# A change to a kernel

A Trainium2 kernel in raw Bass. Each change is traced through the code before it is run; then its result is given, and at the end why.

## The inputs

From the reference program:

~~~python
D_MODEL = 1024
BATCH = 1
SEQ = 512
DEPTH = 1
DEC_BATCH = 8
DEC_SEQ = 8
PAST_LEN = 1024
PAGE_SIZE = 128
GLA_HEADS = 4
GLA_DK = 64
GLA_DV = 128
GLA_GATE_RANK = 16
GLA_TAU = 16.0
GLA_CHUNK = 64
NSA_HEADS = 8
NSA_KV_HEADS = 2
NSA_GROUP = NSA_HEADS // NSA_KV_HEADS
NSA_HD = 64
CMP_LEN = 32
CMP_STRIDE = 16
SEL_BLOCK = 64
N_SEL = 8
WINDOW = 512
NSA_QBLOCK = 128
N_EXPERTS = 32
TOP_K = 4
D_EXPERT = 1024
SWIGLU_LIMIT = 7.0
SWIGLU_ALPHA = 1.702
MOE_BLOCK = 128
RMS_EPS = 1e-6
NEG_INF = -1e30
FORCE_SCORE = 1e4
GLA_QK_WIDTH = GLA_HEADS * GLA_DK
GLA_WIDTH = GLA_HEADS * GLA_DV
NSA_WIDTH = NSA_HEADS * NSA_HD
NSA_KV_WIDTH = 2 * NSA_KV_HEADS * NSA_HD
IN_SPLITS = (GLA_QK_WIDTH, GLA_QK_WIDTH, GLA_WIDTH, GLA_WIDTH, GLA_GATE_RANK,
             NSA_WIDTH, NSA_KV_WIDTH, NSA_KV_WIDTH, NSA_KV_WIDTH, 3 * NSA_HEADS)
D_IN = sum(IN_SPLITS)
MIX_WIDTH = GLA_WIDTH + NSA_WIDTH
kernel_name = "hymba_gla_nsa_moe_adaln_step"
~~~

The reference program's inputs, by name, type and shape:

~~~text
x_prompt: float32 [1, 512, 1024]
x_sample: float32 [8, 8, 1024]
c_prompt: float32 [1, 1024]
c_sample: float32 [8, 1024]
cache_cmp: float32 [1, 80, 128, 2, 2, 64]
cache_sel: float32 [1, 80, 128, 2, 2, 64]
state_win: float32 [1, 8, 512, 2, 2, 64]
state_gla: float32 [1, 8, 4, 64, 128]
page_table: int32 [8, 8]
w_ada: float32 [1, 1024, 6144]
b_ada: float32 [1, 6144]
g_mix: float32 [1, 1024]
g_ffn: float32 [1, 1024]
w_in: float32 [1, 1024, 2856]
w_a2: float32 [1, 16, 256]
b_a: float32 [1, 256]
g_gla: float32 [1, 128]
phi_pe: float32 [1, 2, 32, 64]
phi_w: float32 [1, 2, 2048, 64]
w_out: float32 [1, 1024, 1024]
w_router: float32 [1, 1024, 32]
b_router: float32 [1, 32]
w_gate: float32 [1, 32, 1024, 1024]
b_gate: float32 [1, 32, 1024]
w_up: float32 [1, 32, 1024, 1024]
b_up: float32 [1, 32, 1024]
w_down: float32 [1, 32, 1024, 1024]
b_down: float32 [1, 32, 1024]
g_final: float32 [1024]
~~~

## The kernel

This version passes the check below. Parts that the changes do not touch are left out, as marked.

~~~python
from contextlib import ExitStack
import numpy as np
import concourse.bass as bass
from concourse import mybir
F32 = mybir.dt.float32
F32R = mybir.dt.float32r
BF16 = mybir.dt.bfloat16
I32 = mybir.dt.int32
U32 = mybir.dt.uint32
ALU = mybir.AluOpType
ACT = mybir.ActivationFunctionType
AX = mybir.AxisListType
P = 128
D = 1024
KT = D // P
SEQ = 512
NSEQ, TS = 8, 8
NTOK = SEQ + NSEQ * TS
TILES = [(t * P, P) for t in range(SEQ // P)] + [(SEQ, NSEQ * TS)]
NT = len(TILES)
ST = NT - 1
PAST, PAGE = 1024, 128
GH, DK, DV, GRANK, CHUNK = 4, 64, 128, 16, 64
KVH, GRP, HD = 2, 4, 64
# ... lines 25 to 32 left out
C_NQ = C_GA + GRANK
C_KC, C_KS, C_KW = C_NQ + 512, C_NQ + 768, C_NQ + 1024
# ... lines 35 to 38 left out
GAPS = 16
NCMP_P = SEQ // GAPS - 1
NCMP_S = PAST // GAPS - 1
# ... lines 42 to 44 left out
    cols, parts, at = {}, [], 0
# ... lines 46 to 81 left out
CONST_COLS, CONST_ARRAY, N_CONST_A, N_CONST_B = constants()
class Core:
    def __init__(self, nc, ctx, io):
        self.nc, self.ctx, self.io = nc, ctx, io
# ... lines 86 to 88 left out
        self.top = 0
        self.sems, self.carried = [], []
    def sem(self, name, carry=False):
        s = self.nc.alloc_semaphore(name=name)
        (self.carried if carry else self.sems).append(s)
        return s
# ... lines 95 to 100 left out
    def take(self, words):
        at = self.top
        self.top += (words + 7) // 8 * 8
        return self.arena[:, at:at + words]
    def const(self, name):
        at, n = CONST_COLS[name]
        return self.consts[:, at:at + n]
class Stack:
    def __init__(self, core, at, end, tensor=None):
        self.tensor, self.at, self.end = core.arena if tensor is None else tensor, at, end
    def take(self, words):
        at = self.at
        self.at += (words + 7) // 8 * 8
        assert self.at <= self.end, (self.at, self.end)
        return self.tensor[:, at:at + words]
# ... lines 116 to 123 left out
    shape = list(ap.shape)
    return ap.unsqueeze(dim).to_broadcast(shape[:dim] + [n] + shape[dim:])
def project(core):
    nc, io, ps = core.nc, core.io, core.psum
    mod, proj, x, consts = core.mod, core.proj, core.x, core.consts
    ident = core.const("ident")
    own = Stack(core, core.z0, ARENA)
# ... lines 131 to 153 left out
    s_const, s_c, s_x, s_b, s_g = (core.sem(n) for n in ("const_in", "c_in", "x_in", "b_ada_in", "g_mix_in"))
# ... lines 155 to 163 left out
    core.s_const = s_const
    core.mod_d = nc.dram_tensor("modulation", [9, 6 * D], F32).ap()
    s_modout = core.sem("mod_out")
    with nc.Block() as block:
# ... lines 168 to 235 left out
        def _(dve):
# ... lines 237 to 247 left out
            for who in range(2):
                rows = P if who == 0 else TILES[ST][1]
                bank = 4 if who == 0 else 0
                for n in range(4):
                    dve.wait_ge(s_exps, 4 * who + n + 1)
                    dst = ada[0:rows, 2 * who + n // 2, (n % 2) * 512:(n % 2) * 512 + 512]
# ... lines 254 to 349 left out
def gla(core):
    nc, io, ps = core.nc, core.io, core.psum
    proj, feat, mix = core.proj, core.feat, core.mix
    ident = core.const("ident")
    own = Stack(core, core.z0, core.z1)
# ... lines 355 to 370 left out
    maskp = core.const("gla_p").bitcast(I32)
    masks = core.const("gla_s").bitcast(I32)
    s_in, s_out = core.sem("gla_in"), core.sem("gla_out")
    s_zero, s_ft, s_fa, s_fd = (core.sem(n) for n in ("gla_zeroed", "feat_ps", "feat_by_act", "feat_by_dve"))
    s_z, s_zc, s_l, s_cum, s_e, s_df, s_ke = (core.sem(n) for n in ("gate_ps", "gate_copied", "softplus", "cum_ready", "decays", "to_end", "end_decay"))
    s_qk, s_kend, s_ktp, s_kt = (core.sem(n) for n in ("qk_decayed", "kend_ready", "kt_ps", "kt_ready"))
    s_atp, s_att, s_u, s_s, s_o = (core.sem(n) for n in ("att_ps", "att_ready", "upd_ps", "state_ready", "o_ps"))
    s_kb, s_ub, s_sb = (core.sem(n) for n in ("kb_ready", "updb_ps", "stateb_ready"))
    s_osb, s_ssq, s_r4, s_er, s_mix = (core.sem(n) for n in ("o_copied", "o_sumsq", "o_rstd", "r_exp", "gla_mixed"))
# ... lines 380 to 385 stand in the diff
        return feat[64 * h:64 * h + 64, QN + e:QN + GRP:2, t0:t0 + n], q[:, 2 * h:2 * h + 2, 0:n]
    with nc.Block() as block:
        @block.sync
        def _(sp):
            sp.dma_start(scan, io["consts"][:, N_CONST_A + N_CONST_B:]).then_inc(s_in, 16)
            sp.dma_start(wa2[0:GRANK, :], io["w_a2"].rearrange("a r n -> (a r) n")).then_inc(s_in, 16)
            with nc.allow_non_contiguous_dma(reason="256 biases, one per partition"):
                sp.dma_start(ba, io["b_a"].rearrange("a (j p) -> p (a j)", j=2)).then_inc(s_in, 16)
# ... lines 394 to 399 stand in the diff
            for o, c in ((6, C_KC), (7, C_KS)):
                sp.dma_start(io[f"out_{o}"].rearrange("a b t c h d -> (a b t) (c h d)"),
                             proj[0:64, ST, c:c + 256]).then_inc(core.s_kvout, 16)
            for b in range(NSEQ):
                sp.dma_start(io["out_8"][0, b, SEQ - TS:SEQ].rearrange("t c h d -> t (c h d)"),
                             proj[TS * b:TS * b + TS, ST, C_KW:C_KW + 256]).then_inc(core.s_kvout, 16)
# ... lines 406 to 411 stand in the diff
            sp.dma_start(io["out_9"].rearrange("a b (j e) d v -> (a e d) (b j) v", e=2),
                         ss.rearrange("p b j v -> p (b j) v")).then_inc(s_out, 16)
            sp.wait_ge(s_out, 32)
            sp.wait_ge(core.s_kvout, core.n_kvout)
        @block.gpsimd
        def _(pool):
# ... lines 418 to 423 stand in the diff
                pj = proj[0:n, t, :]
                srcs = [pj[:, c:c + P] for c in (C_NQ, C_NQ + P, C_NQ + 2 * P, C_NQ + 3 * P,
# ... lines 426 to 430 left out
                for i, src in enumerate(srcs):
                    last = pe.transpose(ps[:, base + i // 4, (i % 4) * P:(i % 4) * P + n], src, ident[0:n, 0:n])
                    if i in (3, 7):
                        last.then_inc(s_ft, 1)
                pe.transpose(ps[0:GRANK, base + 2, 2 * P:2 * P + n], pj[:, C_GA:C_GA + GRANK],
                             ident[0:n, 0:n]).then_inc(s_ft, 1)
            pe.wait_ge(s_fa, 4 * NT)
            pe.wait_ge(s_fd, 3 * NT)
            pe.wait_ge(s_in, 80)
# ... lines 440 to 494 left out
        def _(act):
# ... lines 496 to 518 left out
            for t, (t0, n) in enumerate(TILES):
# ... lines 520 to 525 left out
                link(act.activation(r4[0:n, 1, t, :], r4[0:n, 0, t, :], ACT.Ln, scale=1.0 / DV,
                                    bias=core.const("eps")[0:n, :]))
                act.activation(r4[0:n, 1, t, :], r4[0:n, 1, t, :], ACT.Exp, scale=-0.5).then_inc(s_r4, 1)
        @block.vector
        def _(dve):
# ... lines 531 to 605 left out
            for b in range(NSEQ):
                if b >= 2:
                    dve.wait_ge(s_ub, b - 1)
                dve.tensor_scalar(kb[0:64, b % 2, :], kt[0:64, ST, :], core.const("seq_of")[0:64, b:b + 1], None,
                                  ALU.mult).then_inc(s_kb, 1)
                if b == 0:
                    finish_tile(ST - 1)
                if b >= 1:
                    dve.wait_ge(s_ub, b)
                    state_step(ss[:, b - 1], ss[:, b - 1], (b - 1) % 2, 8 + b - 1).then_inc(s_sb, 1)
# ... lines 616 to 621 stand in the diff
    own = Stack(core, core.z0, core.z1)
    NB = NCMP_S
    core.kc = own.take((NSEQ + 1) * NB).rearrange("p (s n) -> p s n", n=NB)
# ... lines 625 to 773 stand in the diff
    core.table = top.take(64).bitcast(I32)
    core.sel = top.take(4 * PAST // PAGE * 256).rearrange("p (u k n) -> p u k n", u=4, k=PAST // PAGE)
    core.win = core.proj[:, 0:ST, 0:SEQ // P * 256].rearrange("p u (k n) -> p u k n", k=SEQ // P)
    core.s_table = core.sem("table2_in", carry=True)
    core.s_sel = [core.sem(f"sel_in{i}", carry=True) for i in range(4)]
    core.s_win = [core.sem(f"old_win_in{i}", carry=True) for i in range(4)]
def load_past(core, eng, b):
    cache = core.io["cache_sel"].rearrange("a n t c h d -> (a n) t (c h d)")
    old_win = core.io["state_win"].rearrange("a b (k p) c h d -> (a b) p k (c h d)", p=P)
    for k in range(PAST // PAGE):
        at = b * PAST // PAGE + k
        page = eng.value_load(core.table[0:1, at:at + 1], min_val=0, max_val=cache.shape[0] - 1)
        eng.dma_start(core.sel[:, b % 4, k, :], cache[bass.ds(page, 1), :, :].rearrange("n t c -> (n t) c")
                      ).then_inc(core.s_sel[b % 4], 16)
    eng.dma_start(core.win[:, b % 4, :, :], old_win[b]).then_inc(core.s_win[b % 4], 16)
def prompt_attention(core):
    nc, io, ps = core.nc, core.io, core.psum
    proj, feat, mix, ident, kc, vc = core.proj, core.feat, core.mix, core.const("ident"), core.kc, core.vc
    own = Stack(core, core.z_att, core.z1)
    core.gates = own.take(NT * 24).rearrange("p (t n) -> p t n", t=NT)
    core.identb = own.take(P // 2).bitcast(BF16)
    core.maskb = own.take((P + 256 + 8 + 8 * NCMP_P) // 2).bitcast(BF16)
    core.z_samp = own.at
# ... lines 797 to 808 left out
    s_zero, s_prep, s_ge = core.sem("kz_zeroed"), core.sem("prompt_prep"), core.sem("gates_exp")
    s_scw, s_scs, s_scc = core.sem("win_scores"), core.sem("sel_scores"), core.sem("cmp_scores")
    s_mx, s_p = core.sem("max_ready"), core.sem("probs_ready")
    s_pt, s_pta, s_ptd, s_o, s_ou = (core.sem(n) for n in ("pT_ps", "pT_by_act", "pT_by_dve", "po_ps", "po_used"))
# ... lines 813 to 815 left out
    with nc.Block() as block:
        @block.gpsimd
        def _(pool):
            for h in range(KVH):
                rows = slice(64 * (1 - h), 64 * (1 - h) + 64)
                pool.memset(kz[rows, :, h, :], 0.0).then_inc(s_zero, 1)
                pool.memset(kzc[rows, h * NCMP_P:(h + 1) * NCMP_P], 0.0).then_inc(s_zero, 1)
            pool.wait_ge(core.s_table, 16)
            load_past(core, pool, 1)
            load_past(core, pool, 3)
        @block.sync
        def _(sp):
            sp.dma_start(core.table[0:1, 0:NSEQ * PAST // PAGE],
                         core.io["page_table"].rearrange("b n -> (b n)").unsqueeze(0)).then_inc(core.s_table, 16)
            sp.wait_ge(core.s_table, 16)
            load_past(core, sp, 0)
            load_past(core, sp, 2)
        def move_pT(eng, k, copy):
            u, r = divmod(k, NR)
            nb = u // GRP + 1
# ... lines 836 to 841 left out
        def _(act):
            act.activation(gates[:, 0:ST, :], proj[:, 0:ST, C_NG:C_NG + 24], ACT.Exp, scale=-1.0)
            act.activation(gates[0:64, ST, :], proj[0:64, ST, C_NG:C_NG + 24], ACT.Exp, scale=-1.0).then_inc(s_ge, 1)
            def exps(u):
                nk = (u // GRP + 1) * P
                act.wait_ge(s_mx, u + 1)
                for h in range(KVH):
                    act.activation(pc[:, u % 2, h, :], ps[:, 4, h * NCMP_P:(h + 1) * NCMP_P], ACT.Exp, scale=SC,
                                   bias=mx[:, u % 2, h:h + 1], accum_out=su[:, u % 2, h:h + 1])
                for b in range(2):
                    for h in range(KVH):
                        last = act.activation(pp[:, u % 2, b, h, 0:nk], ps[:, 2 * b + h, 0:nk], ACT.Exp, scale=SC,
                                              bias=mx[:, u % 2, 2 + 2 * b + h:3 + 2 * b + h],
# ... lines 855 to 864 left out
        def _(dve):
            link = linker(dve, s_dve)
            dve.wait_ge(s_zero, 4)
            for h in range(KVH):
                rows = slice(64 * h, 64 * h + 64)
# ... lines 870 to 873 left out
            at = 0
# ... lines 875 to 978 left out
def sample_attention(core):
    nc, io, ps = core.nc, core.io, core.psum
    proj, feat, mix, ident, kc, vc = core.proj, core.feat, core.mix, core.const("ident"), core.kc, core.vc
    gates, identb, maskb = core.gates, core.identb, core.maskb
    own = Stack(core, core.z_samp, core.z1 - 4 * PAST // PAGE * 256 - 64)
# ... lines 984 to 1005 left out
    number = {x: n for n, x in enumerate(rounds)}
    s_zero, s_q, s_gd, s_gr = (core.sem(n) for n in ("qs_zeroed", "qs_ready", "gates_out", "gate_rows_in"))
    s_tr, s_ea, s_ed = core.sem("tr_ps"), core.sem("tr_by_act"), core.sem("tr_by_dve")
# ... lines 1009 to 1014 left out
    def evacuate(eng, n, copy):
        kind, i, r = rounds[n]
        src = ps[:, T0 + n % 3, :]
        eng.wait_ge(s_tr, n + 1)
        if kind == "p":
            rows = 64 if r == 2 else P
            nb = 3 if r == 2 else 4
            return copy(pT[0:rows, 4 * r:4 * r + nb, :], src[0:rows, 0:nb * P].rearrange("p (k n) -> p k n", n=P))
        s, q = divmod(r, 3)
        if q < 2:
            return copy(kTs[:, s, q * 512:(q + 1) * 512], src)
        return copy(kTw[:, s, :], src)
    def by_act(n):
        return n % 2 == 0
    with nc.Block() as block:
        @block.sync
        def _(sp):
            sp.dma_start(gate_d, gates[0:R, ST, :]).then_inc(s_gd, 16)
            sp.wait_ge(s_gd, 16)
            for b in range(NSEQ):
                sp.dma_start(grow[64 * (b % 2):64 * (b % 2) + 64, b // 2, :],
                             gate_d[TS * b:TS * b + TS, :].rearrange("t (q b) -> q t b", b=3)).then_inc(s_gr, 16)
            for b in range(4, NSEQ, 2):
                sp.wait_ge(s_pv, (b - 4) // 2 + 1)
                load_past(core, sp, b)
            for u in range(2):
                sp.wait_ge(s_rout[u], 64 * NU // 2)
            sp.dma_start(mix[0:R, ST, 512:1024].rearrange("p (q d) -> p q d", d=HD),
                         nsa_d.rearrange("h g b t d -> (b t) (h g) d")).then_inc(s_back, 16)
            sp.wait_ge(s_back, 16)
        @block.gpsimd
        def _(pool):
            pool.memset(qs, 0.0).then_inc(s_zero, 1)
            pool.memset(pc, 0.0).then_inc(s_zero, 1)
            for i in range(NU):
                pool.wait_ge(s_res, i + 1)
                for s in range(2):
                    for h in range(KVH):
                        pool.dma_start(nsa_d[h, :, 2 * i + s, :, :],
                                       res[64 * s + 32 * h:64 * s + 32 * h + 32, i % 2, h * HD:(h + 1) * HD]
                                       ).then_inc(s_rout[i % 2], 16)
                if 2 * i + 5 < NSEQ:
                    pool.wait_ge(s_pv, i + 1)
                    load_past(core, pool, 2 * i + 5)
        @block.scalar
        def _(act):
            def copy(o, s):
                return act.activation(o, s, ACT.Copy)
            def turn(ns):
                for n in ns:
                    if by_act(n):
                        evacuate(act, n, copy).then_inc(s_ea, 1)
# ... lines 1067 to 1085 left out
            def turn(ns):
                for n in ns:
                    if not by_act(n):
                        evacuate(dve, n, dve.tensor_copy).then_inc(s_ed, 1)
# ... lines 1090 to 1147 left out
        def _(pe):
# ... lines 1149 to 1152 left out
            def evacuated(n):
                pe.wait_ge(s_ea, sum(by_act(x) for x in range(n + 1)))
                pe.wait_ge(s_ed, sum(not by_act(x) for x in range(n + 1)))
            def keys(i):
                for r in range(6):
# ... lines 1158 to 1165 left out
                    for k in range(4):
                        src = sel[:, b % 4, 4 * q + k, 0:P] if q < 2 else win[:, b % 4, k, 0:P]
                        last = pe.transpose(ps[:, T0 + n % 3, k * P:(k + 1) * P], src, ident)
                    last.then_inc(s_tr, 1)
            def scores(i):
# ... lines 1171 to 1176 left out
                def rows(s, bank, a, b, rhs, stop):
# ... lines 1178 to 1191 left out
            def weights(i):
# ... lines 1193 to 1210 left out
                for s in range(2):
                    b, c = 2 * i + s, slice(64 * s, 64 * s + 64)
                    def group(br, terms):
                        for k, (w, v) in enumerate(terms):
                            last = pe.matmul(ps[c, O, br * P:(br + 1) * P], w, v, start=(k == 0), stop=(k == len(terms) - 1))
                        return last
# ... lines 1217 to 1234 left out
def output_and_router(core):
    nc, io, ps = core.nc, core.io, core.psum
    x, mix, ident = core.x, core.mix, core.const("ident")
    own = Stack(core, core.pf, core.z1)
    core.gate2 = own.take(2 * D).rearrange("p (w n) -> p w n", w=2)
    core.blocks = own.take(NSLOT + 5).bitcast(I32)
    core.z_moe = own.at
# ... lines 1242 to 1269 left out
    filler = own.take(BLK * 2).bitcast(I32).rearrange("p (c w) -> p c w", w=2)
    zero = upper.take(D)
    bparts = upper.take(3 * 3 * D // 2).bitcast(BF16).rearrange("p (a n) -> p a n", a=3)
    core.h2_d = nc.dram_tensor("h2_rows", [NTOK + BLK, D], F32).ap()
    core.ffn_d = nc.dram_tensor("ffn_rows", [NTOK + BLK, D], F32).ap()
    core.slot_d = nc.dram_tensor("slot_rows", [NSLOT * BLK, 2], I32).ap()
    core.bias_d = nc.dram_tensor("bias_parts", [NE, 3, 3 * D], BF16).ap()
    (s_w, s_wo, s_b, s_rt, s_exp, s_exps, s_exd, s_mt, s_mta, s_mtd, s_yp, s_res, s_rs, s_h, s_hd, s_hd1, s_htp, s_ht, s_lp,
     s_lg, s_nv, s_ew, s_ohr, s_rk, s_cnt, s_slot, s_blk, s_fill, s_bp, s_bo, s_wb, s_tok, s_zero, s_zo) = (core.sem(n) for n in (
         "g_ffn_in", "w_out_in", "biases_in", "router_in", "prompt_mod_in", "sample_mod_in", "scales_ready", "mixT_ps",
         "mixT_by_act", "mixT_by_dve", "y_ps", "residual", "rstd2_ready", "h2_ready", "h2_out0", "h2_out1", "h2T_ps",
# ... lines 1281 to 1293 stand in the diff
                         ).then_inc(s_exp, 16)
            sp.dma_start(gate2[:, 0, :], core.mod_d[0:1, 5 * D:6 * D].to_broadcast([P, D])).then_inc(s_exp, 16)
            sp.dma_start(gffn, io["g_ffn"].to_broadcast([P, D])).then_inc(s_w, 16)
            for s in range(NSEQ):
                rows = slice(TS * s, TS * s + TS)
                sp.dma_start(ex[rows, 1, :, :].rearrange("p v n -> p (v n)"),
                             core.mod_d[1 + s:2 + s, 2 * D:5 * D].to_broadcast([TS, 3 * D])).then_inc(s_exps, 16)
                sp.dma_start(gate2[rows, 1, :], core.mod_d[1 + s:2 + s, 5 * D:6 * D].to_broadcast([TS, D])
                             ).then_inc(s_exps, 16)
            for i, name in enumerate(("b_gate", "b_up", "b_down")):
                sp.dma_start(b32[0:NE, i * D:(i + 1) * D], io[name][0]).then_inc(s_b, 16)
            sp.wait_ge(s_zero, 1)
# ... lines 1306 to 1322 left out
        def _(pool):
            link = linker(pool, s_pool)
            pool.memset(zero, 0.0).then_inc(s_zero, 1)
# ... lines 1326 to 1341 left out
            for t, (t0, n) in enumerate(TILES):
                for j in range(TOPK):
                    pool.indirect_dma_start(core.slot_d, bass.IndirectOffsetOnAxis(ap=slot[0:n, t, j:j + 1].bitcast(U32), axis=0),
                                            pair[0:n, t, j, :].bitcast(I32), None).then_inc(s_scat, 16)
            pool.wait_ge(s_scat, 16 * NT * TOPK)
# ... lines 1347 to 1401 left out
        def _(act):
            link = linker(act, s_act)
            for t, (t0, n) in enumerate(TILES):
                act.wait_ge(s_mt, t + 1)
                act.activation(mixT[:, 0:4, t0:t0 + n], ps[:, 2 * (t % 2), 0:4 * n].rearrange("p (k n) -> p k n", k=4),
                               ACT.Copy).then_inc(s_mta, 1)
            for t, (t0, n) in enumerate(TILES):
                act.wait_ge(s_res, t + 1)
                link(act.activation(junk[0:n, :], x[0:n, t, :], ACT.Square, accum_out=stat[0:n, t:t + 1]))
                link(act.activation(stat[0:n, NT + t:NT + t + 1], stat[0:n, t:t + 1], ACT.Ln,
                                    scale=1.0 / D, bias=core.const("eps")[0:n, :]))
                act.activation(stat[0:n, NT + t:NT + t + 1], stat[0:n, NT + t:NT + t + 1], ACT.Exp,
                               scale=-0.5).then_inc(s_rs, 1)
                act.wait_ge(s_htp, t + 1)
                act.activation(h2T[:, :, 0:n].rearrange("p (a k) n -> p a k n", a=2),
                               ps[:, 0:2, 0:4 * n].rearrange("p a (k n) -> p a k n", k=4), ACT.Copy).then_inc(s_ht, 1)
                act.wait_ge(s_nv, t + 1)
                act.activation(wt[0:n, t, :], v8[0:n, t, 0:TOPK], ACT.Exp, bias=nv0[0:n, t:t + 1],
                               accum_out=wsum[0:n, t:t + 1]).then_inc(s_ew, 1)
        @block.vector
        def _(dve):
            link = linker(dve, s_dve)
            link(dve.memset(ones, 1.0))
            dve.tensor_copy(beforeb, core.const("before"))
            dve.tensor_copy(onesb, bcast(core.const("one")[:, 0], 1, P))
            dve.tensor_copy(pair.bitcast(I32)[:, :, :, 0], bcast(core.const("token"), 2, TOPK)).then_inc(s_wb, 1)
            def scales(who, rows):
                dve.wait_ge(s_exps if who else s_exp, 32 * NSEQ if who else 32)
                dve.scalar_tensor_tensor(ex[0:rows, who, 2, :], ex[0:rows, who, 2, :], 1.0, gffn[0:rows, :], ALU.add, ALU.mult
                                         ).then_inc(s_exd, 1)
            for t, (t0, n) in enumerate(TILES):
                dve.wait_ge(s_mt, t + 1)
# ... lines 1434 to 1439 stand in the diff
                dve.wait_ge(s_lp, t + 1)
                dve.tensor_tensor(lg[0:n, t, :], ps[0:n, 2 + t % 2, 0:NE], br[0:n, :], ALU.add).then_inc(s_lg, 1)
# ... lines 1442 to 1450 left out
                with nc.allow_low_precision(reason="sums of 0 and 1 that are 0 or 1"):
# ... lines 1452 to 1456 left out
            for t, (t0, n) in enumerate(TILES):
# ... lines 1458 to 1468 left out
                dve.tensor_tensor(x[0:n, t, :], x[0:n, t, :], hh, ALU.add).then_inc(s_res, 1)
# ... lines 1470 to 1474 left out
                dve.tensor_tensor(hh, hh, ex[0:n, who, 1, :], ALU.add).then_inc(s_h, 1)
# ... lines 1476 to 1491 left out
            dve.tensor_copy(core.blocks[one, :], ek[one, :]).then_inc(s_blk, 1)
# ... lines 1493 to 1506 left out
    core.moe = Stack(core, 0, words, core.named("expert_buffers", core.z_moe, words))
# ... lines 1508 to 1516 left out
def experts(core):
    nc, ps = core.nc, core.psum
    blocks = core.blocks
# ... lines 1520 to 1524 left out
    own = core.moe
    ident, one = own.take(P), own.take(1)
    w, s_w = core.w, core.s_w
    bias = own.take(3 * D // 2).bitcast(BF16).rearrange("p (m n) -> p m n", m=3)
# ... lines 1529 to 1547 left out
    def landed(j, prev):
        half = j // 2 + (0 if prev is None else 4)
        number = j if prev is None else first_of(prev) + j
        return w[:, half % LANDING, QK * (j % 2):QK * (j % 2 + 1)], half, number
    def used_blocks(eng, n=4):
        return [eng.value_load(blocks[0:1, NSLOT + i:NSLOT + i + 1], min_val=NTOK * TOPK // BLK - i, max_val=NSLOT - i)
                for i in range(n)]
    with nc.Block() as block:
        @block.sync
        def _(sp):
# ... lines 1558 to 1577 left out
            for dst, name in ((ident, "ident"), (one, "one")):
                at, n = CONST_COLS[name]
# ... lines 1580 to 1673 left out
            def turn(src, sem):
                v = src.rearrange("s (p k) -> s k p", k=KT)
                for kt in range(KT):
                    last = pe.transpose(ps[:, TB + kt // 4, (kt % 4) * P:(kt % 4 + 1) * P], v[:, kt, :], ident)
                last.then_inc(sem, 1)
# ... lines 1679 to 1781 left out
        def _(dve):
            nb, nb1, nb2, _ = used_blocks(dve)
            dve.memset(ones, 1.0).then_inc(s_ones, 1)
            def rest_part(j, prev):
                v, _, number = landed(j, prev)
# ... lines 1787 to 1818 left out
            def step(k, prev, last=False):
                at = first_of(prev)
# ... lines 1821 to 1838 left out
def combine(core):
    nc, io = core.nc, core.io
    x, gate2 = core.x, core.gate2
    own = Stack(core, core.z_moe, ARENA)
# ... lines 1843 to 1846 left out
    s_gf, s_one, s_x, s_rs, s_o, s_out, s_act, s_dve = (core.sem(n) for n in (
        "g_final_in", "stat_filled", "x_final", "rstd3_ready", "out_ready", "out_stored", "act_p8", "dve_p8"))
    s_f = [core.sem(f"sums_in{t}") for t in range(NT)]
    with nc.Block() as block:
        @block.sync
        def _(sp):
            for t, (t0, n) in enumerate(TILES):
                sp.dma_start(f[0:n, t, :], core.ffn_d[t0:t0 + n, :]).then_inc(s_f[t], 16)
                if t == 0:
                    sp.dma_start(gfin, io["g_final"].unsqueeze(0).to_broadcast([P, D])).then_inc(s_gf, 16)
            for t, (t0, n) in enumerate(TILES):
                sp.wait_ge(s_o, t + 1)
                dst = io["out_0"][0, t0:t0 + n, :] if t < ST else io["out_1"].rearrange("b t d -> (b t) d")
                sp.dma_start(dst, out[0:n, t, :]).then_inc(s_out, 16)
            sp.wait_ge(s_out, 16 * NT)
        @block.scalar
        def _(act):
            link = linker(act, s_act)
            for t, (t0, n) in enumerate(TILES):
                act.wait_ge(s_x, t + 1)
                if t == 0:
                    act.wait_ge(s_one, 1)
                last = act.activation(junk[0:n, t % 2, :], x[0:n, t, :], ACT.Square, accum_out=stat[0:n, t:t + 1])
                if t < NT - 1:
                    link(last)
            link(last)
            link(act.activation(stat[:, NT:2 * NT], stat[:, 0:NT], ACT.Ln, scale=1.0 / D, bias=core.const("eps")))
            act.activation(stat[:, NT:2 * NT], stat[:, NT:2 * NT], ACT.Exp, scale=-0.5).then_inc(s_rs, 1)
        @block.vector
        def _(dve):
            link = linker(dve, s_dve)
            dve.memset(stat, 1.0).then_inc(s_one, 1)
            def finish(t):
                n = TILES[t][1]
                dve.scalar_tensor_tensor(out[0:n, t, :], x[0:n, t, :], stat[0:n, NT + t:NT + t + 1], gfin[0:n, :],
                                         ALU.mult, ALU.mult).then_inc(s_o, 1)
            for t, (t0, n) in enumerate(TILES):
                dve.wait_ge(s_f[t], 16)
                link(dve.tensor_tensor(f[0:n, t, :], f[0:n, t, :], gate2[0:n, int(t == ST), :], ALU.mult))
                dve.tensor_tensor(x[0:n, t, :], x[0:n, t, :], f[0:n, t, :], ALU.add).then_inc(s_x, 1)
            dve.wait_ge(s_gf, 16)
            dve.wait_ge(s_rs, 1)
            for t in range(NT):
                finish(t)
STAGES = [project, gla, compress, prompt_attention, sample_attention, output_and_router, experts, combine]
INPUTS = ["x_prompt", "x_sample", "c_prompt", "c_sample", "cache_cmp", "cache_sel", "state_win", "state_gla",
          "page_table", "w_ada", "b_ada", "g_mix", "g_ffn", "w_in", "w_a2", "b_a", "g_gla", "phi_pe", "phi_w", "w_out",
          "w_router", "b_router", "w_gate", "b_gate", "w_up", "b_up", "w_down", "b_down", "g_final"]
KV = (2, KVH, HD)
OUTPUTS = [(1, SEQ, D), (NSEQ, TS, D), (1, 1, SEQ) + KV, (1, 1, SEQ) + KV, (1, 1, SEQ) + KV, (1, 1, GH, DK, DV),
           (1, NSEQ, TS) + KV, (1, NSEQ, TS) + KV, (1, NSEQ, SEQ) + KV, (1, NSEQ, GH, DK, DV)]
ZONE = ARENA - 22464 - NT * D - NF * NTOK
def build(nc, io, stages=None):
    with ExitStack() as ctx:
# ... lines 1901 to 1906 stand in the diff
        core.proj = core.proj_flat.rearrange("p (t n) -> p t n", t=NT)
        core.z0, core.z1 = core.top, core.top + ZONE
        mixed = Stack(core, core.z1, ARENA)
        core.mix = mixed.take(NT * D).rearrange("p (t d) -> p t d", t=NT)
        core.feat = mixed.take(NF * NTOK).rearrange("p (i n) -> p i n", i=NF)
# ... lines 1912 to 1914 left out
def kernel(**inputs):
# ... lines 1916 to 1918 left out
    arrays, io = {}, {}
    for name in INPUTS:
        a = np.ascontiguousarray(inputs[name])
        arrays["in_" + name] = a
        io[name] = nc.dram_tensor("in_" + name, a.shape, mybir.dt.from_np(a.dtype), kind="ExternalInput").ap()
    arrays["consts"] = CONST_ARRAY
    io["consts"] = nc.dram_tensor("consts", CONST_ARRAY.shape, F32, kind="ExternalInput").ap()
    for i, shape in enumerate(OUTPUTS):
        io[f"out_{i}"] = nc.dram_tensor(f"out_{i}", shape, F32, kind="ExternalOutput").ap()
# ... lines 1928 to 1930 left out
~~~

## The check

Each version is built for the chip and then run in the instruction-level simulator with its race detector on. The run must end, and the outputs must be finite and agree with the reference within bounds. A version can fail by a data race, a semaphore race, a deadlock, NaN or inf, wrong values, a read of memory that it has not written, or a refusal by the build. The simulator fills memory that was never written with NaN and refuses most reads of bytes that still belong to an earlier tile.

## Change 1, to the kernel above

~~~diff
--- before.py
+++ after.py
@@ -380,6 +380,7 @@
     s_dve, s_act = core.sem("dve_p2"), core.sem("act_p2")
     core.s_kvout = core.sem("kv_stored")
     core.n_kvout = 0
+    page_buffers(core)
     BPB = 3
     def queries(bank, t0, n, h, e):
         q = ps[64 * e:64 * e + 64, bank, :].rearrange("p (i n) -> p i n", i=4)
@@ -394,6 +395,16 @@
             sp.dma_start(ggla, io["g_gla"].to_broadcast([P, DV])).then_inc(s_in, 16)
             sp.dma_start(ss, io["state_gla"].rearrange("a b (j e) d v -> (a e d) (b j) v", e=2)
                          .rearrange("p (b j) v -> p b j v", j=2)).then_inc(s_in, 16)
+            sp.dma_start(core.page_no[0:1, 0:2 * NTILE], io["page_table"].rearrange("b n -> (b n)").unsqueeze(0)
+                         ).then_inc(core.s_pageno, 16)
+            for h in range(KVH):
+                rows = slice(64 * h, 64 * h + 64)
+                for c in range(2):
+                    for u in range(2):
+                        sp.dma_start(core.phi[rows, c, :, 64 * u:64 * u + 64],
+                                     io["phi_w"][0, c, u * GAPS * HD:(u + 1) * GAPS * HD].rearrange("(l d) n -> d l n", d=HD)
+                                     ).then_inc(core.s_phi, 16)
+                sp.dma_start(core.pe_in[0:2 * CL, rows], io["phi_pe"].rearrange("a c l d -> (a c l) d")).then_inc(core.s_phi, 16)
             for o, c in ((2, C_KC), (3, C_KS), (4, C_KW)):
                 sp.dma_start(io[f"out_{o}"].rearrange("a b (t p) c h d -> p (a b t) (c h d)", p=P),
                              proj[:, 0:ST, c:c + 256]).then_inc(core.s_kvout, 16)
@@ -406,6 +417,9 @@
             sp.dma_start(io["out_8"][0, :, 0:SEQ - TS].rearrange("b t c h d -> b (t c h d)"),
                          io["state_win"][0, :, TS:SEQ].rearrange("b t c h d -> b (t c h d)")).then_inc(core.s_kvout, 16)
             core.n_kvout = 16 * (6 + NSEQ)
+            sp.wait_ge(core.s_pageno, 16)
+            for i, page in page_numbers(core, sp, 0, range(SLOTS // 2)):
+                load_page(core, sp, 0, i, page)
             sp.wait_ge(s_s, 1 + SEQ // CHUNK)
             sp.dma_start(io["out_5"].rearrange("a b (j e) d v -> (a b e d) j v", e=2), st[:, 0, :, :]).then_inc(s_out, 16)
             sp.wait_ge(s_sb, NSEQ)
@@ -418,6 +432,9 @@
             pool.memset(qd, 0.0).then_inc(s_zero, 1)
             pool.memset(att, 0.0).then_inc(s_zero, 1)
             pool.memset(qdb, 0.0).then_inc(s_zero, 1)
+            pool.wait_ge(core.s_pageno, 16)
+            for i, page in page_numbers(core, pool, 1, range(SLOTS // 2)):
+                load_page(core, pool, 1, i, page)
         @block.tensor
         def _(pe):
             for t, (t0, n) in enumerate(TILES):
@@ -616,6 +633,26 @@
             dve.wait_ge(s_ub, NSEQ)
             state_step(ss[:, NSEQ - 1], ss[:, NSEQ - 1], (NSEQ - 1) % 2, 8 + NSEQ - 1).then_inc(s_sb, 1)
             finish_tile(ST)
+CL = 2 * GAPS
+SLOTS = 8
+NTILE = NSEQ * PAST // (2 * PAGE)
+SUBS = PAST // GAPS
+def page_buffers(core):
+    own = Stack(core, 0, core.z_consts)
+    core.phi = own.take(2 * GAPS * P).rearrange("p (c l n) -> p c l n", c=2, l=GAPS)
+    early = own.take(SLOTS // 2 * 512).rearrange("p (u n) -> p u n", u=SLOTS // 2)
+    core.pages = [early[:, i, :] for i in range(SLOTS // 2)]
+    core.pe_in = own.take(P)
+    core.page_no = own.take(64).bitcast(I32)
+    core.s_phi, core.s_pageno = (core.sem(n, carry=True) for n in ("phi_in", "page_numbers_in"))
+    core.s_page = [[core.sem(f"page_in{i}_{u}", carry=True) for u in range(2)] for i in range(SLOTS)]
+def page_numbers(core, eng, u, tiles):
+    return [(i, eng.value_load(core.page_no[0:1, 2 * i + u:2 * i + u + 1], min_val=0, max_val=core.io["cache_cmp"].shape[1] - 1))
+            for i in tiles]
+def load_page(core, eng, u, i, page):
+    cache = core.io["cache_cmp"].rearrange("a n t c h d -> (a n) t (c h d)")
+    eng.dma_start(core.pages[i % SLOTS][:, 256 * u:256 * u + 256],
+                  cache[bass.ds(page, 1), :, :].rearrange("n t c -> (n t) c")).then_inc(core.s_page[i % SLOTS][u], 16)
 def compress(core):
     nc, io, ps = core.nc, core.io, core.psum
     proj, ident = core.proj, core.const("ident")
@@ -625,149 +662,158 @@
     core.vc = own.take((NSEQ + 1) * P).rearrange("p (s n) -> p s n", n=P)
     kc, vc = core.kc, core.vc
     core.z_att = own.at
-    CL = 2 * GAPS
-    phi = own.take(2 * CL * P).rearrange("p (c l n) -> p c l n", c=2, l=CL)
-    RING = 2 * PAST // PAGE
-    rows = own.take(RING * 256).rearrange("p (u n) -> p u n", u=RING)
-    kvT = own.take(2 * 2 * PAST).rearrange("p (c s n) -> p c s n", c=2, s=2)
-    pe_in, peb = own.take(P), own.take(2)
-    vT = own.take(2 * NB).rearrange("p (s n) -> p s n", n=NB)
-    table = own.take(64).bitcast(I32)
-    NPG = NSEQ * PAST // PAGE
-    NGRP = 1 + NSEQ // 2
-    NP0 = SEQ // PAGE // 2
-    PAIRS = [(0, 0, q) for q in range(NP0)] + [(g, s, q) for g in range(1, NGRP) for s in range(2)
-                                               for q in range(PAST // PAGE // 2)]
-    PPG = RING // 2
-    UPTO = [NP0 + PPG * g for g in range(NGRP)]
-    def group(g):
-        return (NSEQ, 1, NCMP_P) if g == 0 else (2 * g - 2, 2, NCMP_S)
-    def starts(i):
-        g = PAIRS[i][0]
-        return g if g > 0 and i == UPTO[g - 1] + 1 else None
-    s_in, s_zero, s_pt = (core.sem(n) for n in ("phi_in", "phi_zeroed", "table_in"))
-    s_page = [core.sem(f"page_in{i}") for i in range(RING)]
-    s_tr, s_tra, s_trd, s_acc = (core.sem(n) for n in ("kvT_ps", "kvT_by_act", "kvT_by_dve", "cmp_ps"))
-    s_peT, s_pec, s_pebc = (core.sem(n) for n in ("peT_ps", "peT_ready", "pe_bias"))
-    s_kc, s_vt, s_vtp, s_vc = (core.sem(n) for n in ("kc_ready", "vT_ready", "vc_ps", "vc_ready"))
-    cache = io["cache_cmp"].rearrange("a n t c h d -> (a n) t (c h d)")
+    phi, pe_in = core.phi, core.pe_in
+    late = own.take(SLOTS // 2 * 512).rearrange("p (u n) -> p u n", u=SLOTS // 2)
+    core.pages = pages = core.pages + [late[:, i, :] for i in range(SLOTS // 2)]
+    HALF = NSEQ // 2
+    AT_P, AT_PE = HALF * PAST, HALF * PAST + SEQ
+    COLS = AT_PE + CL
+    SUB_P, SUB_PE = HALF * SUBS, HALF * SUBS + SEQ // GAPS
+    kvT = own.take(2 * COLS).rearrange("p (c n) -> p c n", c=2)
+    part = own.take(2 * 296).rearrange("p (c n) -> p c n", c=2)
+    whole = own.take(2 * 2 * 296).rearrange("p (u c n) -> p u c n", u=2, c=2)
+    vT = own.take((NSEQ + 1) * NB).rearrange("p (s n) -> p s n", n=NB)
+    ROUNDS = ([("prompt", c) for c in range(2)] + [("pe", 0)] + [("tile", i) for i in range(NTILE // 2)]
+              + [("tile", i) for i in range(NTILE // 2, NTILE // 2 + 4)] + [("v", 0), ("v", NSEQ)]
+              + [("tile", i) for i in range(NTILE // 2 + 4, NTILE)] + [("v", HALF)])
+    number = {x: n for n, x in enumerate(ROUNDS)}
+    FIRST = number[("tile", NTILE // 2)]
+    LAST = number[("v", HALF)]
+    s_tr, s_tra, s_trd = (core.sem(n) for n in ("rounds_ps", "rounds_by_act", "rounds_by_dve"))
+    s_acc, s_part, s_whole, s_kc, s_vt = (core.sem(n) for n in ("sums_ps", "other_half_moved", "halves_added", "kc_ready", "vT_ready"))
+    def evacuated(eng, n):
+        eng.wait_ge(s_tra if n % 2 == 0 else s_trd, n // 2 + 1)
+    def evacuate(eng, n, copy):
+        kind, i = ROUNDS[n]
+        src = ps[:, n % 4, :]
+        eng.wait_ge(s_tr, n + 1)
+        if kind == "prompt":
+            return copy(kvT[:, i, AT_P:AT_PE], src)
+        if kind == "pe":
+            return copy(kvT[:, :, AT_PE:COLS], src[:, 0:2 * CL].rearrange("p (c n) -> p c n", c=2))
+        if kind == "tile":
+            if n == FIRST or n == FIRST + 1:
+                eng.wait_ge(s_acc, 4)
+            at = (i % (NTILE // 2)) * 2 * PAGE
+            return copy(kvT[:, :, at:at + 2 * PAGE], src.rearrange("p (c n) -> p c n", c=2))
+        seqs, nb = (1, NCMP_P) if i == NSEQ else (HALF, NCMP_S)
+        return copy(vc[0:nb, i:i + seqs, :], src[0:nb, 0:seqs * P].rearrange("p (s n) -> p s n", n=P))
+    def subs(half):
+        return SUB_PE + 2 if half == 0 else HALF * SUBS
     with nc.Block() as block:
-        def results(act, g):
-            first, n, nb = group(g)
-            act.wait_ge(s_acc, g + 1)
-            if g == 0:
-                for c in range(2):
-                    last = act.activation(peb[:, c:c + 1], ps[:, 4 + 2 * c, nb:nb + 1], ACT.Copy)
-                last.then_inc(s_pebc, 1)
-                act.wait_ge(s_pebc, 1)
-            src = [ps[:, 4 + 2 * c + g % 2, 0:n * nb].rearrange("p (s n) -> p s n", n=nb) for c in range(2)]
-            act.activation(kc[:, first:first + n, 0:nb], src[0], ACT.Identity, bias=peb[:, 0:1]).then_inc(s_kc, 1)
-            if g > 0:
-                act.wait_ge(s_vtp, g)
-            act.activation(vT[:, 0:n, 0:nb], src[1], ACT.Identity, bias=peb[:, 1:2]).then_inc(s_vt, 1)
-        def kv_copy(eng, i, copy):
-            g, s, q = PAIRS[i]
-            if g > 0 and i < UPTO[g - 1] + 2:
-                eng.wait_ge(s_acc, g)
-            return copy(kvT[:, :, s, q * 2 * PAGE:(q + 1) * 2 * PAGE], ps[:, i % 4, :].rearrange("p (c n) -> p c n", c=2))
-        def v_out(dve, g):
-            first, n, nb = group(g)
-            dve.wait_ge(s_vtp, g + 1)
-            dve.tensor_copy(vc[0:nb, first:first + n, :],
-                            ps[0:nb, 6 + g % 2, 256:256 + n * P].rearrange("p (s n) -> p s n", n=P)).then_inc(s_vc, 1)
+        @block.sync
+        def _(sp):
+            for i0 in range(SLOTS // 2, NTILE, 4):
+                for i, page in page_numbers(core, sp, 0, range(i0, i0 + 4)):
+                    if i >= SLOTS:
+                        sp.wait_ge(s_tr, number[("tile", i - SLOTS)] + 1)
+                    load_page(core, sp, 0, i, page)
         @block.gpsimd
         def _(pool):
-            pool.memset(kvT[:, :, 1, CL:SEQ], 0.0).then_inc(s_zero, 1)
-            for h in range(KVH):
-                pool.wait_ge(s_zero, 1 + h)
-                pool.memset(phi[64 * h:64 * h + 64, :, :, 64 * (1 - h):64 * (1 - h) + 64], 0.0).then_inc(s_zero, 1)
+            for i0 in range(SLOTS // 2, NTILE, 4):
+                for i, page in page_numbers(core, pool, 1, range(i0, i0 + 4)):
+                    if i >= SLOTS:
+                        pool.wait_ge(s_tr, number[("tile", i - SLOTS)] + 1)
+                    load_page(core, pool, 1, i, page)
+        @block.tensor
+        def _(pe):
+            def turn(n):
+                kind, i = ROUNDS[n]
+                if n >= 4:
+                    evacuated(pe, n - 4)
+                out = ps[:, n % 4, :]
+                if kind == "prompt":
+                    for t in range(ST):
+                        last = pe.transpose(out[:, t * P:(t + 1) * P], proj[:, t, C_KC + i * P:C_KC + (i + 1) * P], ident)
+                elif kind == "pe":
+                    pe.wait_ge(core.s_phi, 160)
+                    last = pe.transpose(out[:, 0:2 * CL], pe_in[0:2 * CL, :], ident[0:2 * CL, 0:2 * CL])
+                elif kind == "tile":
+                    for u in range(2):
+                        pe.wait_ge(core.s_page[i % SLOTS][u], 16 * (i // SLOTS + 1))
+                        for c in range(2):
+                            last = pe.transpose(out[:, c * 256 + u * P:c * 256 + (u + 1) * P],
+                                                pages[i % SLOTS][:, 256 * u + c * P:256 * u + (c + 1) * P], ident)
+                else:
+                    pe.wait_ge(s_vt, {0: 1, NSEQ: 2, HALF: 3}[i])
+                    seqs, nb = (1, NCMP_P) if i == NSEQ else (HALF, NCMP_S)
+                    for s in range(seqs):
+                        last = pe.transpose(out[0:nb, s * P:(s + 1) * P], vT[:, i + s, 0:nb], ident)
+                last.then_inc(s_tr, 1)
+            def accumulate(half, upto):
+                pe.wait_ge(s_tra, (upto + 1) // 2)
+                pe.wait_ge(s_trd, upto // 2)
+                for c in range(2):
+                    for l in range(GAPS):
+                        for h in range(KVH):
+                            if half == 1 and l == 0:
+                                pe.wait_ge(s_whole, 2 * c + h + 1)
+                            rows = slice(64 * h, 64 * h + 64)
+                            last = pe.matmul(ps[:, 4 + 2 * c + h, 0:subs(half)], phi[rows, c, l, :],
+                                             kvT[rows, c, l:l + GAPS * (subs(half) - 1) + 1:GAPS],
+                                             start=(l == 0), stop=(l == GAPS - 1))
+                            if l == GAPS - 1:
+                                last.then_inc(s_acc, 1)
+            for n in range(FIRST):
+                turn(n)
+            accumulate(0, FIRST)
+            for n in range(FIRST, LAST):
+                turn(n)
+            accumulate(1, LAST)
+            turn(LAST)
         @block.scalar
         def _(act):
-            for h in range(KVH):
-                for c in range(2):
-                    act.dma_start(phi[64 * h:64 * h + 64, c, :, 64 * h:64 * h + 64],
-                                  io["phi_w"][0, c].rearrange("(l d) n -> d l n", d=HD)).then_inc(s_in, 16)
-                act.dma_start(pe_in[0:2 * CL, 64 * h:64 * h + 64],
-                              io["phi_pe"].rearrange("a c l d -> (a c l) d")).then_inc(s_in, 16)
-            for i in range(len(PAIRS)):
-                if i % 2 == 0:
-                    act.wait_ge(s_tr, i + 1)
-                    kv_copy(act, i, lambda o, s: act.activation(o, s, ACT.Copy)).then_inc(s_tra, 1)
-                if starts(i):
-                    results(act, starts(i) - 1)
-            results(act, NGRP - 1)
+            def copy(o, s):
+                return act.activation(o, s, ACT.Copy)
+            def move_half(half):
+                n = subs(half)
+                for g in range(4):
+                    c, h = divmod(g, 2)
+                    act.wait_ge(s_acc, 4 * half + g + 1)
+                    if half == 1:
+                        act.wait_ge(s_whole, 4)
+                    to, of = slice(64 * h, 64 * h + 64), slice(64 * (1 - h), 64 * (1 - h) + 64)
+                    act.activation(part[to, c, 0:n], ps[of, 4 + g, 0:n], ACT.Copy).then_inc(s_part, 1)
+            def finish(half):
+                for c, dst in enumerate((kc, vT)):
+                    act.wait_ge(s_whole, 4 * half + 2 * c + 2)
+                    if half == 0 and c == 0:
+                        act.wait_ge(s_whole, 4)
+                    pe_bias = whole[:, 0, c, SUB_PE:SUB_PE + 1]
+                    out = dst[:, HALF * half:HALF * (half + 1), 0:NCMP_S]
+                    blocks = whole[:, half, c, 0:HALF * SUBS].rearrange("p (s n) -> p s n", n=SUBS)[:, :, 0:NCMP_S]
+                    act.activation(out, blocks, ACT.Identity, bias=pe_bias).then_inc(s_vt if c else s_kc, 1)
+                    if half == 0:
+                        act.activation(dst[:, NSEQ, 0:NCMP_P], whole[:, 0, c, SUB_P:SUB_P + NCMP_P], ACT.Identity,
+                                       bias=pe_bias).then_inc(s_vt if c else s_kc, 1)
+            for n in range(0, FIRST, 2):
+                evacuate(act, n, copy).then_inc(s_tra, 1)
+            move_half(0)
+            finish(0)
+            for n in range(FIRST + FIRST % 2, LAST, 2):
+                evacuate(act, n, copy).then_inc(s_tra, 1)
+            move_half(1)
+            finish(1)
+            if LAST % 2 == 0:
+                evacuate(act, LAST, copy).then_inc(s_tra, 1)
         @block.vector
         def _(dve):
-            dve.wait_ge(s_peT, 1)
-            dve.tensor_copy(kvT[:, :, 1, 0:CL], ps[:, 5, 0:2 * CL].rearrange("p (c l) -> p c l", c=2)).then_inc(s_pec, 1)
-            for i in range(len(PAIRS)):
-                if i % 2 == 1:
-                    dve.wait_ge(s_tr, i + 1)
-                    kv_copy(dve, i, dve.tensor_copy).then_inc(s_trd, 1)
-                if starts(i):
-                    v_out(dve, starts(i) - 1)
-            v_out(dve, NGRP - 1)
-        @block.tensor
-        def _(pe):
-            def accumulate(g):
-                _, n, nb = group(g)
-                pe.wait_ge(s_tra, UPTO[g] // 2)
-                pe.wait_ge(s_trd, UPTO[g] // 2)
-                if g == 0:
-                    n = 2
-                    pe.wait_ge(s_pec, 1)
-                    pe.wait_ge(s_zero, 1 + KVH)
-                if g >= 2:
-                    pe.wait_ge(s_vt, g - 1)
-                    pe.wait_ge(s_vc, g - 1)
-                for c in range(2):
-                    for l in range(CL):
-                        last = pe.matmul(ps[:, 4 + 2 * c + g % 2, 0:n * nb].rearrange("p (s n) -> p s n", n=nb),
-                                         phi[:, c, l, :], kvT[:, c, 0:n, l:l + GAPS * (nb - 1) + 1:GAPS],
-                                         start=(l == 0), stop=(l == CL - 1))
-                last.then_inc(s_acc, 1)
-            def v_back(g):
-                _, n, nb = group(g)
-                pe.wait_ge(s_vt, g + 1)
-                for s in range(n):
-                    last = pe.transpose(ps[0:nb, 6 + g % 2, 256 + s * P:256 + (s + 1) * P], vT[:, s, 0:nb], ident)
-                last.then_inc(s_vtp, 1)
-            for i, (g, s, q) in enumerate(PAIRS):
-                if i >= 4:
-                    pe.wait_ge(s_tra if i % 2 == 0 else s_trd, (i - 4) // 2 + 1)
-                for u in range(2):
-                    k = 2 * (i - NP0) + u
-                    if g > 0:
-                        pe.wait_ge(s_page[k % RING], 16 * (k // RING + 1))
-                    for c in range(2):
-                        src = (rows[:, k % RING, c * P:(c + 1) * P] if g > 0
-                               else proj[:, 2 * q + u, C_KC + c * P:C_KC + (c + 1) * P])
-                        last = pe.transpose(ps[:, i % 4, c * 256 + u * P:c * 256 + (u + 1) * P], src, ident)
-                last.then_inc(s_tr, 1)
-                if i == 0:
-                    pe.wait_ge(s_in, 96)
-                    pe.transpose(ps[:, 5, 0:2 * CL], pe_in[0:2 * CL, :], ident[0:2 * CL, 0:2 * CL]).then_inc(s_peT, 1)
-                if i == UPTO[g] - 1:
-                    accumulate(g)
-                if starts(i):
-                    v_back(g - 1)
-            v_back(NGRP - 1)
-        @block.sync
-        def _(sp):
-            sp.dma_start(table[0:1, 0:NPG], io["page_table"].rearrange("b n -> (b n)").unsqueeze(0)).then_inc(s_pt, 16)
-            sp.wait_ge(s_pt, 16)
-            def load(k, u):
-                page = sp.value_load(table[0:1, bass.ds(k, 1)] if not isinstance(k, int) else table[0:1, k:k + 1],
-                                     min_val=0, max_val=cache.shape[0] - 1)
-                sp.dma_start(rows[:, u, :], cache[bass.ds(page, 1), :, :].rearrange("n t c -> (n t) c")
-                             ).then_inc(s_page[u], 16)
-            for u in range(RING):
-                load(u, u)
-            with sp.Fori(1, NPG // RING) as q:
-                for u in range(RING):
-                    if u % 2 == 0:
-                        sp.wait_ge(s_tr, NP0 + PPG * (q - 1) + u // 2 + 1)
-                    load(RING * q + u, u)
+            def add_halves(half):
+                n = subs(half)
+                for g in range(4):
+                    c, h = divmod(g, 2)
+                    dve.wait_ge(s_part, 4 * half + g + 1)
+                    rows = slice(64 * h, 64 * h + 64)
+                    dve.tensor_tensor(whole[rows, half, c, 0:n - 1], ps[rows, 4 + g, h:n - 1 + h],
+                                      part[rows, c, 1 - h:n - h], ALU.add).then_inc(s_whole, 1)
+            for n in range(1, FIRST, 2):
+                evacuate(dve, n, dve.tensor_copy).then_inc(s_trd, 1)
+            add_halves(0)
+            for n in range(FIRST + 1 - FIRST % 2, LAST, 2):
+                evacuate(dve, n, dve.tensor_copy).then_inc(s_trd, 1)
+            add_halves(1)
+            if LAST % 2 == 1:
+                evacuate(dve, LAST, dve.tensor_copy).then_inc(s_trd, 1)
 BIG = 1e28
 def past_buffers(core):
     top = Stack(core, core.z1 - 4 * PAST // PAGE * 256 - 64, core.z1)
@@ -1281,13 +1327,16 @@
          "h2T_ready", "logits_ps", "logits_ready", "neg_max", "weights_exp", "chosen", "ranks_ps", "ranks_read",
          "slots_ready", "blocks_ready", "filler_ready", "bias_parts", "bias_out", "bf16_consts", "fillers_out", "zero_ready", "zeros_out"))
     s_dve, s_act, s_pool = core.sem("dve_p6"), core.sem("act_p6"), core.sem("pool_p6")
-    s_scat = core.sem("slots_scattered")
+    s_scat, s_x = core.sem("slots_scattered"), core.sem("x_again_in")
     s_h2o = [s_hd, s_hd1]
     core.w, core.mats, core.s_w = expert_weights(core)
     with nc.Block() as block:
         @block.sync
         def _(sp):
             sp.dma_start(wout, io["w_out"].rearrange("a (p k) n -> (a p) k n", k=KT)).then_inc(s_wo, 16)
+            for t, (t0, n) in enumerate(TILES):
+                src = io["x_prompt"][0, t0:t0 + n, :] if t < ST else io["x_sample"].rearrange("b t d -> (b t) d")
+                sp.dma_start(x[0:n, t, :], src).then_inc(s_x, 16)
             sp.dma_start(wr, io["w_router"].rearrange("a (p k) n -> (a p) k n", k=KT)).then_inc(s_rt, 16)
             sp.dma_start(br, io["b_router"].to_broadcast([P, NE])).then_inc(s_rt, 16)
             sp.dma_start(ex[:, 0, :, :].rearrange("p v n -> p (v n)"), core.mod_d[0:1, 2 * D:5 * D].to_broadcast([P, 3 * D])
@@ -1434,6 +1483,7 @@
                 dve.tensor_copy(mixT[:, 4:8, t0:t0 + n],
                                 ps[:, 2 * (t % 2) + 1, 0:4 * n].rearrange("p (k n) -> p k n", k=4)).then_inc(s_mtd, 1)
             dve.wait_ge(s_w, 16)
+            dve.wait_ge(s_x, 16 * NT)
             scales(0, P)
             def choose(t):
                 n = TILES[t][1]
@@ -1901,6 +1951,7 @@
         core = Core(nc, ctx, io)
         core.x = core.take(NT * D).rearrange("p (t d) -> p t d", t=NT)
         core.mod = core.take(3 * 512).rearrange("p (b n) -> p b n", b=3)
+        core.z_consts = core.top
         core.consts = core.take(N_CONST_A + N_CONST_B)
         core.pf = core.top
         core.proj_flat = core.take(NT * DIN)
~~~

### Trace

1. Hunks in order.
 - gla setup calls `page_buffers(core)`, which lays phi, four page slots, pe_in and page_no over arena words 0 to `z_consts`.
 - gla SP adds the page-table load (s_pageno) and ten DMAs on s_phi, then u=0 pages for tiles 0–3.
 - gla Pool adds u=1 pages for tiles 0–3.
 - New module names and helpers; s_page is 8×2 carried semaphores.
 - compress is rewritten: rounds in banks 0–3, sums in banks 4–7, and s_acc, s_part, s_whole, s_vt.
 - output_and_router reloads x on s_x; DVE waits for it.
 - build records `z_consts`.

2. Does the overlay fit? x takes 5·1024 = 5120 words and mod 1536, so `z_consts` is 6656. phi takes 2·16·128 = 4096, early 2048 (6144), pe_in 128 (6272), page_no 64 (6336). It fits, with consts untouched above.

3. Who still needs x or mod? project reads both, and gla starts in a later Block. gla, compress and both attention stages name neither in the printed lines. The modulation is fetched from `core.mod_d`. The mod_out wait in project is left out, but s_modout is not a carried semaphore. x is needed again for the residual: `dve.wait_ge(s_x, 16 * NT)` = 80 matches five DMAs, and stands before `scales(0, P)` and the residual add. ACT reads x only after s_res. Reloaded rows are 0:n per tile, from the inputs. Whether project changes x in place is not printed. In the old code the same x fed the residual.

4. Do the gla semaphore counts still hold? s_in still has scan, wa2, ba, ggla and ss, that is 80, as PE waits. The new DMAs use their own semaphores. s_phi gets per h four phi parts plus one pe_in, so 2·5·16 = 160, equal to `pe.wait_ge(core.s_phi, 160)`. Both SP and Pool wait s_pageno 16, the only increment, before value_load. SP issues that DMA ahead of any wait shown between, so Pool is not stuck.

5. phi shape: the source `phi_w[0, c, u*1024:(u+1)*1024]` becomes d=64, l=16, n=64; the destination is [64,16,64]. All 64h rows, both c and both u are filled. The old zero blocks are not needed, since each matmul uses only `phi[rows, c, l, :]` with 64 rows.

6. Page slots. NTILE = 32, and page_no index 2i+u reaches 63. In gla, i = 0..3 indexes the four early slots. In compress the list has eight. Tile 4 uses late slot 4, with no wait needed. Tile 8 reuses slot 0 after s_tr ≥ number[tile 0]+1 = 4. Its semaphore then goes 16→32, and PE waits 16·(8//8+1) = 32. Tile 31 uses slot 7, waits for tile 23's transposes, and PE expects 64. Only one DMA per (slot, u) is in flight, always from one queue, so partial increments cannot mix. Each DMA semaphore reaches its full count before a read, as the Trainium skill's DMA page requires.

7. Round numbers: prompt 0–1, pe 2, tiles 0–15 at 3–18, so FIRST = 19. Tiles 16–19 are 19–22, v0 is 23, v8 is 24, tiles 20–31 are 25–36, and LAST = 37. ACT evacuates 0,2..18, then 20..36. DVE evacuates 1..17, then 19..35, then 37. `accumulate(0, 19)` waits s_tra 10 and s_trd 9, exactly those. `accumulate(1, 37)` waits 19 and 18, also exact. Bank reuse: turn n waits evacuation of n−4; turn 37 waits round 33 on DVE, done before add_halves(1).

8. Can kvT be overwritten under accumulate(0)? Rounds 19 (DVE) and 20 (ACT) wait `s_acc, 4`, the completion of all four groups; later rounds follow on the same engines, and the writes land in columns 0–4095. Closed.

9. Index bounds: subs(0) = 256+32+2 = 290. The last moving index is 15+16·289 = 4639, inside COLS = 4640. subs(1) = 256, last 4095. N = 290 fits one bank.

10. Does splitting the window give the right sum? Output rows 0–63 are the first 16 taps, 64–127 the last 16. For h=0 ACT moves rows 64–127 to part rows 0–63; DVE adds ps 0:n−1 and part 1:n, so sub s plus s+1. For h=1 part rows 64–127 hold the first taps; ps is 1:n and part 0:n−1. Both are right. whole reaches column 288 in half 0, which is SUB_PE, the pe bias (subs 288 and 289). Half 1 fills 0–254; the last one read is 3·64+62 = 254, so nothing unwritten is read. Moving 64 partitions across is also done by the `queries` copy, between 64·e and 64·h.

11. PSUM banks 4–7: does row tiling collide? The heads use different row tiles, but banks 4+2c and 5+2c are distinct. The Trainium skill's PSUM page forbids different row tiles in one bank at once; this avoids it. Each bank has one open group, so `start=(l == 0)` clears nobody else's bits. ACT reads bank 4+g after s_acc, DVE after s_part, and PE restarts it after s_whole ≥ 2c+h+1, reached through DVE after ACT. Ordered.

12. part and whole reuse: move_half(1) waits s_whole 4, so DVE has read the old part. whole is separate per half. finish(0) waits for 4 before using K. finish(1) waits for 6 and 8. The DVE add has one PSUM input and one SBUF input, which is legal.

13. Could it lock? Turn 23 needs s_vt 1, from finish(0), which needs s_whole 4, from DVE's add after s_part, from ACT after s_acc 4, issued by PE before turn 19. Turn 24 also needs round 20, which ACT takes after finish(0) and which needs s_tr 21 and `s_acc, 4`, the latter already met in move_half(0). Turn 37 needs s_vt 3, from finish(1), after s_acc 8, which PE has already issued. The chain has no cycle. s_vt order: half 0, prompt, half 1, matching {0:1, 8:2, 4:3}.

14. Space in compress: 568+1152+2048+9280+592+1184+568 = 15392 words, below the old layout's more than 20000. Semaphore count falls slightly. Four page registers at once equals what `used_blocks` holds. vc rows read later are 0:63 or 0:31, all written.

15. Forecast: no fault found. The riskiest access is overlaying x, closed by the x reload and `dve.wait_ge(s_x, 16 * NT)`; the next is reusing kvT, closed by `eng.wait_ge(s_acc, 4)`. The remaining doubt lies in unprinted parts of project and the stage change. A pass is expected.

Verdict before the run: it passes the check (chance of passing: 85 in 100).

### Result

The version passed the check. It also gave the right result on a Trainium2 chip.

## Why change 1 passed

A near version failed with a semaphore race:

~~~text
SemaphoreRace: SP (I-1347) increments semaphore 135:page_in0 from 16 to 32 and is not ordered after Pool (I-2050)'s wait for it >= 16, which can be met by Pool (I-1415) (incremented it to 16) and also by this update: on hardware the wait may pass after either.
~~~

From that version to this one:

~~~diff
--- before.py
+++ after.py
@@ -646,5 +646,5 @@
     core.page_no = own.take(64).bitcast(I32)
     core.s_phi, core.s_pageno = (core.sem(n, carry=True) for n in ("phi_in", "page_numbers_in"))
-    core.s_page = [core.sem(f"page_in{i}", carry=True) for i in range(SLOTS)]
+    core.s_page = [[core.sem(f"page_in{i}_{u}", carry=True) for u in range(2)] for i in range(SLOTS)]
 def page_numbers(core, eng, u, tiles):
     return [(i, eng.value_load(core.page_no[0:1, 2 * i + u:2 * i + u + 1], min_val=0, max_val=core.io["cache_cmp"].shape[1] - 1))
@@ -653,5 +653,5 @@
     cache = core.io["cache_cmp"].rearrange("a n t c h d -> (a n) t (c h d)")
     eng.dma_start(core.pages[i % SLOTS][:, 256 * u:256 * u + 256],
-                  cache[bass.ds(page, 1), :, :].rearrange("n t c -> (n t) c")).then_inc(core.s_page[i % SLOTS], 16)
+                  cache[bass.ds(page, 1), :, :].rearrange("n t c -> (n t) c")).then_inc(core.s_page[i % SLOTS][u], 16)
 def compress(core):
     nc, io, ps = core.nc, core.io, core.psum
@@ -730,6 +730,6 @@
                     last = pe.transpose(out[:, 0:2 * CL], pe_in[0:2 * CL, :], ident[0:2 * CL, 0:2 * CL])
                 elif kind == "tile":
-                    pe.wait_ge(core.s_page[i % SLOTS], 32 * (i // SLOTS + 1))
                     for u in range(2):
+                        pe.wait_ge(core.s_page[i % SLOTS][u], 16 * (i // SLOTS + 1))
                         for c in range(2):
                             last = pe.transpose(out[:, c * 256 + u * P:c * 256 + (u + 1) * P],
~~~

The place most easily broken is a page slot filled by two queues: SP loads `u` = 0 and Pool `u` = 1 of each tile. The line that keeps it right is `core.s_page = [[core.sem(f"page_in{i}_{u}", carry=True) for u in range(2)] for i in range(SLOTS)]`, with `.then_inc(core.s_page[i % SLOTS][u], 16)`. Each semaphore then has one queue and one DMA in flight. Tile 8 reuses slot 0 only after `s_tr` reaches 4, and PE had to see 16 in both of slot 0's semaphores before that.

The near version gave both queues one `page_in0`. The message shows it: Pool (I-1415) takes it to 16, SP (I-1347) from 16 to 32, and Pool (I-2050) waits for 16, which either load can meet. PE's own wait there was for 32, the full total of both loads. The Pool wait is in no printed line, so what it guards is not shown.

The rule that decides lies behind the message: a wait must not be meetable by an increment that it does not count and that is ordered neither after the wait nor after the increments it counts. The Trainium skill's DMA page agrees: a semaphore shared by two DMAs in flight can reach a count before either has fully landed. What the near version would do on a chip is not run.

The trace in hindsight. Step 6 decided it: "Only one DMA per (slot, u) is in flight, always from one queue, so partial increments cannot mix" is the property whose loss the near version shows.

Step 14 is false in "below the old layout's more than 20000": the old buffers total 568+1152+8192+4096+4096+128+8+128+64 = 18432 words. The new 15392 is right, and still smaller.

Step 15 ranked the x overlay and kvT first, while the shared slot semaphore was the fault that actually occurred nearby.

Step 3 rested on left-out lines of `project` and the stages; step 10's transfer across partitions leaned on the `queries` copy, and step 14's rows read from vc on left-out readers. The pass and the correct chip result settle these doubts for this version.

To carry over. When a change splits the loads of one buffer between two DMA queues, check, for every wait on their semaphores, that each increment it does not count is ordered after the wait or after the increments it counts; a semaphore for each queue's load makes this easier to keep.
